# A change to a kernel

A Trainium2 kernel in raw Bass. Each change is traced through the code before it is run; then its result is given, and at the end why.

## The inputs

From the reference program:

~~~python
D_MODEL = 2048
BATCH = 1
SEQ = 512
DEPTH = 1
CHUNK = 64
N_MIXERS = 2
EPS = 1e-6
SSM_EXPAND = 2
D_INNER = SSM_EXPAND * D_MODEL
SSM_HEADDIM = 64
SSM_HEADS = D_INNER // SSM_HEADDIM
SSM_GROUPS = 8
SSM_HEADS_PER_GROUP = SSM_HEADS // SSM_GROUPS
SSM_STATE = 128
SSM_CONV = 4
SSD_CHUNK = CHUNK
CONV_DIM = D_INNER + 2 * SSM_GROUPS * SSM_STATE
SSM_IN = D_INNER + CONV_DIM + SSM_HEADS
DT_MIN = 1e-3
DT_MAX = 1e-1
POOL_EXPAND = 2
D_POOL = POOL_EXPAND * D_MODEL
POOL_WINDOWS = (2, 4, 8, 16)
POOL_GROUPS = len(POOL_WINDOWS)
POOL_GROUP_DIM = D_POOL // POOL_GROUPS
D_MIX = D_MODEL
D_RNN = D_MIX // 2
RNN_BLOCKS = 16
RNN_BLOCK = D_RNN // RNN_BLOCKS
CONV_WIDTH = 4
LRU_C = 8.0
MLA_HEADS = 8
QK_NOPE = 128
QK_ROPE = 64
V_HEAD = 128
D_ATT = MLA_HEADS * V_HEAD
Q_LORA = 512
KV_LORA = 512
ROPE_THETA = 10000.0
Q_BLOCK = 128
IN_SPLITS = (D_RNN, D_RNN, Q_LORA, KV_LORA, QK_ROPE, D_ATT)
D_IN = D_RNN + D_RNN + Q_LORA + KV_LORA + QK_ROPE + D_ATT
ADA_SCALE = 0.5
def setup_inputs(seed=0):
    out = dict(first_inputs(seed))
    for name, value in second_inputs(seed + 1).items():
        if name != "x":
            out[name + "_2"] = value
    return out
def setup_inputs(seed=0):
    import zlib
    import numpy as np
    out = dict(_drawn_inputs(seed))
    spreads = {}
    factors = {'ssm_conv_b': 5.634,
     'b_ada_2': 5.668,
     'conv_b_2': 8.0,
     'b_rg_a_2': 200.0,
     'b_rg_x_2': 64.0,
     'q_a_norm_2': 8.0,
     'w_uq_2': 3.723,
     'kv_a_norm_2': 8.0,
     'q_norm_nope_2': 8.0,
     'q_norm_rope_2': 8.0,
     'k_norm_nope_2': 8.0,
     'k_norm_rope_2': 8.0,
     'w_rg_a_2': 2.772}
    for name, (base, spread) in spreads.items():
        noise = np.random.default_rng([zlib.crc32(name.encode()), seed]).standard_normal(out[name].shape)
        drawn = base * np.exp(spread * noise) if base else spread * noise
        out[name] = __import__('jax').numpy.asarray(drawn.astype(out[name].dtype))
    for name, factor in factors.items():
        out[name] = (out[name] * factor).astype(out[name].dtype)
    return out
~~~

## The kernel

This version passes the check below. Parts that the changes do not touch are left out, as marked.

~~~python
from contextlib import ExitStack
import numpy as np
import concourse.bass as bass
from concourse import mybir
F32 = mybir.dt.float32
F32R = mybir.dt.float32r
I32 = mybir.dt.int32
ALU = mybir.AluOpType
ACT = mybir.ActivationFunctionType
AX_X = mybir.AxisListType.X
P = 128
SEQ = 512
NT = SEQ // P
# ... lines 14 to 46 left out
ATT_HEADS = 8
NOPE, ROPE, VH = 128, 64, 128
QH = NOPE + ROPE
PAIRS = ATT_HEADS // 2
# ... lines 51 to 71 left out
U_OUT2 = U_PAIR + PAIRS * 4
U_END = U_OUT2 + OUT_PANELS * OUT2_UPP
def landed_before(unit):
    return L_OUT1 + (unit - U_OUT1) // RING + (unit > U_OUT1)
LRU_STEPS = 18
ROUND = 1.5 * 2 ** 23
PI32 = 3.1415925
TURN = (6.28125, 2.0 ** -9 - 2.0 ** -16, 2 * np.pi - 6.28125 - 2.0 ** -9 + 2.0 ** -16)
X_BANKS = 6
X_EARLY = 5
LAST_SCAN = (1, 2, 4, 5, 7, 8, 10, 11, 13)
ADA_AT = 6
LAST_X1 = (OUT_PANELS - 1) * TCOL
GATE_BANKS = (2, 3, 6, 7)
# ... lines 86 to 100 stand in the diff
    def done(self, instruction):
        instruction.then_inc(self.sem, 1)
        self.n += 1
    def wait(self, behind=0):
        self.eng.wait_ge(self.sem, self.base + (self.n - behind))
    def enter(self, g, per):
        self.base = (g - 1) * per
        self.first = self.n
    def leave(self, times, per):
        assert self.n - self.first == per, (self.n - self.first, per)
        self.n = self.first + times * per
        self.base = 0
def columns(ap, start, size):
    return ap[:, bass.ds(start, size)]
def build_program(nc, x, ln_g, final_g, ssm_w_in, ssm_conv_w, ssm_conv_b, ssm_dt_bias, ssm_a_log, ssm_d,
                  ssm_norm_g, ssm_w_out, c_2, positions_2, w_ada_2, b_ada_2, w_in_2, conv_w_2, conv_b_2,
                  w_rg_a_2, b_rg_a_2, w_rg_x_2, b_rg_x_2, lru_lambda_2, q_a_norm_2, w_uq_2, kv_a_norm_2,
                  w_ukv_2, q_norm_nope_2, q_norm_rope_2, k_norm_nope_2, k_norm_rope_2, w_out_2, inv_freq, out):
    ctx = ExitStack()
    with ctx:
# ... lines 121 to 125 left out
        def sb(name, shape, dt=F32, scope=ctx):
            return scope.enter_context(nc.sbuf_tensor(name, shape, dt))
# ... lines 128 to 131 left out
        ps = ctx.enter_context(nc.psum_tensor("ps", [P, 8, 512], F32))
# ... lines 133 to 137 left out
        cols = sb("cols", [P, 4 * P])
        ysq = sb("ysq", [P, SEQ])
# ... lines 140 to 144 left out
        x1_part = sb("x1_part", [P, 2, NT])
# ... lines 146 to 197 left out
        rope_t = sb("rope_t", [P, 2, NT, ROPE // 2])
        lconst = sb("lconst", [P, 8, RNN_BLOCKS])
        kr_tok = sb("kr_tok", [P, NT, ROPE])
# ... lines 201 to 229 left out
        scope_a = ExitStack()
        c_hi = sb("c_hi", [P, 2 * LORA_KB, SEQ], F32R, scope_a)
# ... lines 232 to 236 left out
        yh_lo = sb("yh_lo", [P, RNN_BLOCKS, SEQ], F32R, scope_a)
# ... lines 238 to 240 left out
        xo = sb("xo", [P, NT, TCOL], F32, scope_a)
        kv_odd = sb("kv_odd", [P, NT, 2, NOPE + VH], F32, scope_a)
        kv_tok = (kv_even, kv_odd)
        scope_q = ExitStack()
        pt_even = sb("pt_even", [P, NT, SEQ], F32, scope_q)
        scope_q.close()
        oo = sb("oo", [P, NT, TCOL], F32, scope_a)
        pt_odd = sb("pt_odd", [P, NT, SEQ], F32, scope_a)
        pt = (pt_even, pt_odd)
        prob = [sb(f"prob{i}", [P, (3 + i // 2) * P], F32, scope_a) for i in range(NT)]
        ident_r = sb("ident_r", [P, P], F32R, scope_a)
        mask_r = sb("mask_r", [P, P], F32R, scope_a)
        qt = sb("qt", [P, 2, SEQ], F32, scope_a)
        kt = sb("kt", [P, 2, SEQ], F32, scope_a)
        qpt = sb("qpt", [P, SEQ], F32, scope_a)
        kpt = sb("kpt", [P, SEQ], F32, scope_a)
# ... lines 257 to 264 stand in the diff
        nrs, ratio = (ysq[:, 48 + k * 8:56 + k * 8].rearrange("p (t h) -> p t h", t=NT) for k in range(2))
        sm = ysq[:, 64:96].rearrange("p (k n) -> p k n", k=4)
        scope_a.close()
        scope2.close()
        latent_sq = (gd_sq[:], gr[:, 3, :])
        def y2_block(b, low):
            if b < RNN_BLOCKS:
                return (c_hi, c_lo)[low][:, b, :]
            return (yh_hi, yh_lo)[low][:, b - RNN_BLOCKS, :]
        scope_e = ExitStack()
        x1t = sb("x1t", [P, NT, D], F32, scope_e)
        xh = sb("xh", [P, NT, D], F32, scope_e)
        scope_e.close()
        scope_e2 = ExitStack()
# ... lines 279 to 285 left out
        invf = sb("invf", [P, ROPE // 2], F32, scope_e2)
        ra = [ysq[:, i * P:(i + 1) * P].rearrange("p (t n) -> p t n", t=NT) for i in range(3)]
        le = [ysq[:, 3 * P + i * RNN_BLOCKS:3 * P + (i + 1) * RNN_BLOCKS] for i in range(4)]
# ... lines 289 to 295 left out
        root_asked = sem("root_asked")
        root_done = sem("root_done")
# ... lines 298 to 391 left out
        gains_landed = sem("gains_landed")
# ... lines 393 to 412 left out
        pe_turned = sem("pe_turned")
        qk_ready = sem("qk_ready")
# ... lines 415 to 421 left out
        head_read = sem("head_read")
# ... lines 423 to 450 left out
        def _(sp):
# ... lines 452 to 474 left out
            def load_dt():
                sp.dma_start(dt_raw[:], w_in_rows[:, :, D_INNER + CONV_DIM:]).then_inc(dt_landed, 16)
                sp.dma_start(bias_b[:], ssm_dt_bias[0].partition_broadcast(P)).then_inc(dt_landed, 16)
                sp.dma_start(alog_b[:], ssm_a_log[0].partition_broadcast(P)).then_inc(dt_landed, 16)
# ... lines 479 to 565 left out
            sp.dma_start(gateb[:], final_g.partition_broadcast(P)).then_inc(gateb_landed, 16)
# ... lines 567 to 589 left out
            sp.dma_start(invf[:], inv_freq.partition_broadcast(P)).then_inc(rope_in_landed, 16)
            sp.wait_ge(x1g_ready, NT * OUT_PANELS)
            sp.dma_start(gateb[:], b_ada_2[0, 2 * D:].partition_broadcast(P)).then_inc(gateb_landed, 16)
# ... lines 593 to 598 left out
            for u in range(KR_UNITS):
                load(U_KR + u - RING + 1, u, unit_ap(w_raw, u, ROPE),
                     w2_rows[:, u * UKT:(u + 1) * UKT, COL_KR:COL_KR + ROPE])
# ... lines 602 to 605 left out
            with sp.Fori(0, PAIRS) as i:
# ... lines 607 to 635 left out
        def _(pool):
# ... lines 637 to 651 left out
            st.done(nc.gpsimd.memset(ysq[:], 0.0))
# ... lines 653 to 658 left out
            def load_cs(g, c):
                src = cs_rows[bass.ds(g * HPG, HPG), c * Q:(c + 1) * Q]
                pool.dma_start(csb[:, c % 2, :, :], src.partition_broadcast(P)).then_inc(csb_landed[c % 2], 16)
# ... lines 662 to 685 left out
                        pool.wait_ge(ysq_summed, 1)
                    pool.wait_ge(y_stored, g * 16)
                    pool.sem_inc(yt_free, 1)
            walk(pool, body)
            pool.wait_ge(h_lo_ready, KB)
            pool.wait_ge(x1_free, 16 * (OUT_PANELS + 1))
            st.done(nc.gpsimd.memset(wblk[:], 0.0))
            st.wait()
            pool.sem_inc(gates_free, 1)
            def load_gates(j):
                pool.wait_ge(gates_free, j + 1)
                for kind, w in enumerate((w_rg_a_2, w_rg_x_2)):
                    for h in range(2):
# ... lines 699 to 713 stand in the diff
                                    pattern=[[-1, P]], channel_multiplier=1).then_inc(mask_ready, 1)
            pool.wait_ge(gains_landed, 64)
# ... lines 716 to 722 stand in the diff
                pool.wait_ge(tile_read, g * 8 + NT)
                parts = [q_tok[:, :, :, NOPE + k * ROPE // 2:NOPE + (k + 1) * ROPE // 2] for k in range(2)]
                for k in range(4):
                    st.done(nc.gpsimd.tensor_tensor(
                        rt[k][:], parts[k % 2],
                        turn_q[:, k, :, :].unsqueeze(2).broadcast_to([P, NT, 2, ROPE // 2]), ALU.mult))
                st.wait()
                if g:
                    pool.wait_ge(pe_turned, g + 1)
                else:
                    pool.wait_ge(kpe_turned, 1)
                nc.gpsimd.tensor_tensor(qpe[:, :, :, 0:ROPE // 2], rt[0][:], rt[1][:], ALU.subtract)
                nc.gpsimd.tensor_tensor(qpe[:, :, :, ROPE // 2:], rt[2][:], rt[3][:], ALU.add
                                        ).then_inc(rope_turned, 1)
        @block.scalar
        def _(act):
            act.wait_ge(rows_zeroed, 1)
            for at, gain in ((ROW_LN, ln_g[0]), (ROW_CONV_W[0], ssm_conv_w[0, 0]), (ROW_CONV_W[1], ssm_conv_w[0, 1]),
                             (ROW_QA, q_a_norm_2[0]), (ROW_KVA, kv_a_norm_2[0])):
                src = gain.rearrange("(b c) -> b c", c=P)
                act.dma_start(vrows[at:at + src.shape[0], 0, :], src).then_inc(gain_rows_landed, 16)
            act.wait_ge(consts_made, 1)
            nc.scalar.activation(th_c[:], ones[:, 0:KB], ACT.Sqrt)
            def x_std(t):
                act.wait_ge(dve_step, 2 * t + 1)
                nc.scalar.activation(xrs[:, t:t + 1], xrs[:, t:t + 1], ACT.Sqrt).then_inc(root_done, 1)
# ... lines 749 to 755 left out
            def hi(g, u):
# ... lines 757 to 763 left out
                nc.scalar.activation(w_hi[:, s, :], w_raw[:, s, :], ACT.Copy).then_inc(hi_ready, 1)
            act.wait_ge(cols_ready, 1)
            for kb in range(KB):
                if kb % UKT == 0:
                    hi(0, kb // UKT)
                if kb == 3 * UKT:
                    act.wait_ge(cols_ready, 2)
                    nc.scalar.activation(th_c[:], cols[:, ROW_C:ROW_C + KB], ACT.Tanh, scale=0.5
                                         ).then_inc(c_tanh_ready, 1)
                act.wait_ge(x_turned, kb + 1)
                nc.scalar.activation(hn_hi[:, kb, :], ps[:, 2 + kb % X_BANKS, :], ACT.Copy,
                                     scale=cols[:, ROW_LN + kb:ROW_LN + kb + 1]).then_inc(hn_hi_ready, 1)
            act.wait_ge(consts_made, 2)
            def dt_hi():
                act.wait_ge(dt_landed, 16 * 4)
                nc.scalar.activation(dt_w[:, :, 0, :], dt_raw[:], ACT.Copy).then_inc(dt_w_ready, 1)
# ... lines 780 to 787 left out
            def take_raw(g, j):
# ... lines 789 to 792 left out
                nc.scalar.activation(xraw[:, 2 * j:2 * j + 2, 3:], ps[:, b:b + 2, :], ACT.Copy
# ... lines 794 to 873 left out
            def split_hi(unit, slot, landed):
                act.wait_ge(raw_landed[slot], landed * 16)
                act.wait_ge(unit_used, unit - RING + 1)
                nc.scalar.activation(w_hi[:, slot, :], w_raw[:, slot, :], ACT.Copy).then_inc(hi_ready, 1)
# ... lines 878 to 880 left out
            def y_hi(j):
                for b in (2 * j, 2 * j + 1):
# ... lines 883 to 886 left out
                    nc.scalar.activation(y_block(b, 0), y_in[:, j % 2, b % 2, :], ACT.Copy,
                                         scale=cols[:, ROW_NORM + b:ROW_NORM + b + 1]).then_inc(y_hi_ready, 1)
# ... lines 889 to 897 left out
            act.wait_ge(root_asked, 1)
            nc.scalar.activation(yrs, yrs, ACT.Sqrt).then_inc(root_done, 1)
            def x1_squares(i):
                for t in range(NT):
# ... lines 902 to 906 left out
                    nc.scalar.activation(ysq[:], x1p[:, t, :], ACT.Square, accum_out=x1_part[:, 0, t:t + 1]
# ... lines 908 to 910 left out
                for t in range(NT):
                    if t:
                        act.wait_ge(x1g_squared, i * NT + t)
                    nc.scalar.activation(ysq[:], x1p[:, t, :], ACT.Square, accum_out=x1_part[:, 1, t:t + 1]
                                         ).then_inc(x1g_squared, 1)
            def x1_last_squares():
                i = OUT_PANELS - 1
                for t in range(NT):
# ... lines 919 to 922 left out
                    nc.scalar.activation(ps[:, 4, :], x1p[:, t, :], ACT.Square, accum_out=x1_part[:, 0, t:t + 1]
# ... lines 924 to 926 left out
                    nc.scalar.activation(ps[:, 5, :], xh[:, t, LAST_X1:], ACT.Square, accum_out=x1_part[:, 1, t:t + 1]
# ... lines 928 to 939 left out
            act.wait_ge(root_asked, 2)
            for r in (x1rr, x1rs):
                nc.scalar.activation(r, r, ACT.Sqrt).then_inc(root_done, 1)
            act.wait_ge(x1_rms_ready, 1)
            for t in (2, 3):
                nc.scalar.activation(xh[:, t, 0:TCOL], x1t[:, t, 0:TCOL], ACT.Copy, scale=x1rr[:, t:t + 1]
# ... lines 946 to 953 left out
            def make_h_hi(kb):
                act.wait_ge(h_mod_ready, kb + 1)
                nc.scalar.activation(h_hi[:, kb, :], h_mod[:, kb % 4, :], ACT.Copy).then_inc(h_hi_ready, 1)
# ... lines 957 to 968 left out
            for u in range(UPP):
                if u == UPP - 1:
                    for n in range(2):
# ... lines 972 to 975 left out
                        nc.scalar.activation(xr[:, n, :], ps[:, n, :], ACT.Copy).then_inc(f_bank_freed, 1)
# ... lines 977 to 984 left out
            def kr_hi(u):
                act.wait_ge(raw_landed[u], (landed_before(U_KR) + 1) * 16)
                act.wait_ge(unit_used, U_KR + u - RING + 1)
                nc.scalar.activation(unit_ap(w_hi, u, 2 * ROPE)[:, :, 0:ROPE], unit_ap(w_raw, u, ROPE), ACT.Copy
                                     ).then_inc(hi_ready, 1)
            def make_c_hi(b):
                at = b + ROW_QA
                nc.scalar.activation(c_hi[:, bass.ds(b, 1), :].rearrange("p o n -> p (o n)"),
                                     qkvc[:, bass.ds(b, 1), :].rearrange("p o n -> p (o n)"), ACT.Copy,
                                     scale=cols[:, bass.ds(at, 1)]).then_inc(c_hi_ready, 1)
            def panels(part, unit, count, dst, lru=None, first=0):
                with act.Fori(first, count) as i:
                    for u in range(UPP):
# ... lines 998 to 1000 left out
                        if u == UPP - 1:
                            act.wait_ge(f_bank_done, i + (part * 4 + 1))
                            nc.scalar.activation(dst[:, bass.ds(i * 2, 1), :], ps[:, 0:1, :], ACT.Copy
                                                 ).then_inc(f_bank_freed, 1)
                            act.wait_ge(unit_used, i * UPP + (unit + UPP))
                            nc.scalar.activation(dst[:, bass.ds(i * 2 + 1, 1), :], ps[:, 1:2, :], ACT.Copy
                                                 ).then_inc(f_bank_freed, 1)
                            if lru is not None:
                                act.wait_ge(var_ready, i + (lru + 1))
                                nc.scalar.activation(lt[4][:], lt[4][:], ACT.Sqrt).then_inc(dev_ready, 1)
# ... lines 1011 to 1044 left out
            act.wait_ge(root_asked, 3)
            nc.scalar.activation(small[:, 12:24], small[:, 12:24], ACT.Sqrt).then_inc(root_done, 1)
# ... lines 1047 to 1050 left out
            act.wait_ge(gains_landed, 64)
            act.wait_ge(latent_rms_ready, 1)
            def read_tile(g, t):
# ... lines 1054 to 1058 left out
                if t < 4:
# ... lines 1060 to 1063 left out
                    nc.scalar.activation(q_tok[:, t, :, :].rearrange("p h n -> p (h n)"), acc, ACT.Copy,
                                         scale=rsq[:, t:t + 1])
                    nc.scalar.activation(q_sq[:, t, :, :].rearrange("p h n -> p (h n)"), acc, ACT.Square,
                                         scale=rsq[:, t:t + 1]).then_inc(tile_read, 1)
                else:
                    r = rskv[:, t - 4:t - 3]
                    nc.scalar.activation(kv_tok[g % 2][:, t - 4, :, :].rearrange("p h n -> p (h n)"),
                                         ps[:, bank, :], ACT.Copy, scale=r)
                    keys = ps[:, bank, :].rearrange("p (h n) -> p h n", h=2)[:, :, 0:NOPE]
                    nc.scalar.activation(k_sq[:, t - 4, :, :], keys, ACT.Square, scale=r).then_inc(tile_read, 1)
            def pair_hi(n):
                split_hi(U_PAIR + n, n % RING, landed_before(U_PAIR) + 1 + n // RING)
            def make_y2_hi(b):
                src = xr[:, b, :] if b < RNN_BLOCKS else ga[:, b - RNN_BLOCKS, :]
                if b >= RNN_BLOCKS:
                    act.wait_ge(head_read, b - RNN_BLOCKS + 1)
# ... lines 1080 to 1093 stand in the diff
                for h, bank in enumerate(K_BANKS):
# ... lines 1095 to 1101 stand in the diff
                g = p + 1
                cur = g < PAIRS
                for k in range(8):
                    if cur and k in (2, 4, 6):
                        for t in range(k + 1, min(k + 3, 8)):
                            read_tile(g, t)
                    if cur and k == 6:
                        pair_hi(g * 4 + 6)
                    h, qb = head_and_rows(k)
                    n = (qb + 1) * P
                    act.wait_ge(max_ready, p * 8 + k + 1)
                    if p or k >= 4:
                        act.wait_ge(prob_turned, p * 8 + k - 3)
                    nc.scalar.activation(prob[k % 4][:, 0:n], ps[:, score_bank(p, k), 0:n], ACT.Exp,
                                         bias=sm[:, 1, k:k + 1], scale=nrs[:, qb, h:h + 1],
                                         accum_out=sm[:, 2, k:k + 1]).then_inc(exp_ready, 1)
                    if k == 0:
                        if p:
                            act.wait_ge(head_read, p * 2)
                        nc.scalar.activation(gth[:], ga[:, 2 * p:2 * p + 2, :], ACT.Tanh, scale=0.5
                                             ).then_inc(ga_tanh_ready, 1)
                    if cur and k in (2, 3):
                        pair_hi(g * 4 + 2 + k)
# ... lines 1125 to 1133 stand in the diff
                if cur:
                    turned(g)
            for t in range(4):
                read_tile(0, t)
            for n in range(4, 6):
                pair_hi(n)
            for t in range(4, 8):
                read_tile(0, t)
            for n in range(6, 8):
                pair_hi(n)
            act.wait_ge(mask_ready, 1)
            nc.scalar.activation(ident_r[:], ident[:], ACT.Copy)
            nc.scalar.activation(mask_r[:], maskn[:], ACT.Copy).then_inc(mask_ready, 1)
            turned(0)
            for p in range(PAIRS):
                scores(p)
            pair_hi(PAIRS * 4 + 7)
            for b in range(KB - 2, KB):
                make_y2_hi(b)
# ... lines 1153 to 1170 left out
        def _(dve):
# ... lines 1172 to 1175 left out
            def x_recip(t):
                dve.wait_ge(root_done, t + 1)
# ... lines 1178 to 1187 left out
            nc.vector.tensor_copy(cols[:, 0:P], ps[:, 7, 0:P]).then_inc(cols_ready, 1)
# ... lines 1189 to 1193 left out
            def conv_and_c():
                dve.wait_ge(cols_ready, 2)
                for k in range(TAPS + 1):
                    at = ROW_CONV_W[k] if k < TAPS else ROW_CONV_B
                    st.done(nc.vector.tensor_scalar(convc[:, k, :], cols[:, at:at + CONV_BLOCKS], 0.5, None,
                                                    ALU.mult))
                dve.wait_ge(c_tanh_ready, 1)
                st.done(nc.vector.scalar_tensor_tensor(silu_c[:], th_c[:], 1.0, cols[:, ROW_C:ROW_C + KB],
# ... lines 1202 to 1210 left out
            for kb in range(KB):
                if kb % UKT == 0:
                    lo(0, kb // UKT)
                if kb == 2 * UKT:
                    dve.wait_ge(cols_turned, 2)
                    nc.vector.tensor_copy(cols[:, P:], ps[:, 6, P:]).then_inc(cols_ready, 1)
                dve.wait_ge(hn_hi_ready, kb + 1)
                nc.vector.scalar_tensor_tensor(hn_lo[:, kb, :], ps[:, 2 + kb % X_BANKS, :],
                                               cols[:, ROW_LN + kb:ROW_LN + kb + 1],
# ... lines 1220 to 1232 left out
            def dt_abs():
# ... lines 1234 to 1236 left out
                st.done(nc.vector.tensor_tensor(v[:], sums[:, :, 0, :], bias_b[:].unsqueeze(1).broadcast_to(
# ... lines 1238 to 1320 left out
            def y_add(gq, half):
                parts = ([seg[:, 0:4, :].rearrange("p r q -> p (r q)"), seg[:, 4:8, :].rearrange("p r q -> p (r q)")],
                         [xdt[:].rearrange("p r d -> p (r d)"), xw[:].rearrange("p r d -> p (r d)")])[half]
                dve.wait_ge(y_part_squared, gq * 3 + (3 if half else 1))
                if half:
                    st.wait()
                for acc, part in zip((ysq, ysq_b), parts):
                    st.done(nc.vector.tensor_tensor(acc[:], acc[:], part, ALU.add))
            def chunk_prepare(gp, c):
# ... lines 1330 to 1342 left out
                st.done(nc.vector.tensor_tensor(
                    xdt[:], ps[:, 4, :].rearrange("p (r d) -> p r d", r=HPG),
                    gprep[:, c, :].unsqueeze(2).broadcast_to([P, HPG, HD]), ALU.mult))
                st.wait()
                dve.wait_ge(we_ready, n)
                st.done(nc.vector.tensor_tensor(xw[:], xdt[:], we[:, 0:HPG].unsqueeze(2).broadcast_to([P, HPG, HD]),
                                                ALU.mult))
                dve.wait_ge(decay_ready, n)
                nc.vector.tensor_tensor(seg[:], seg[:], cbm[:].unsqueeze(1).broadcast_to([P, HPG, Q]), ALU.mult
                                        ).then_inc(chunk_mid, 1)
                if c:
                    dve.wait_ge(in_decay_ready, gp * 3 + c)
                    nc.vector.tensor_tensor(csb[:, s, :, :], csb[:, s, :, :],
                                            bct[:, 1, c * Q:(c + 1) * Q].unsqueeze(1).broadcast_to([P, HPG, Q]),
                                            ALU.mult).then_inc(c_decayed, 1)
            def chunk_collect(gp, c):
# ... lines 1359 to 1362 left out
                elif c < NQ - 1:
                    st.done(nc.vector.tensor_tensor(
                        state[:], state[:], we[:, HPG:].unsqueeze(2).broadcast_to([P, HPG, HD]), ALU.mult))
# ... lines 1366 to 1442 left out
            def y_lo(j):
                for b in (2 * j, 2 * j + 1):
                    dve.wait_ge(y_hi_ready, b + 1)
                    nc.vector.scalar_tensor_tensor(y_block(b, 1), y_in[:, j % 2, b % 2, :],
                                                   cols[:, ROW_NORM + b:ROW_NORM + b + 1],
# ... lines 1448 to 1452 left out
            for j in range(len(LAST_SCAN), Y_HALF):
                if j == Y_HALF // 2 + 2:
# ... lines 1455 to 1457 left out
                    st.done(nc.vector.tensor_tensor(ysq[:], ysq[:], gz[:, 0, :], ALU.add))
                    st.done(nc.vector.tensor_tensor(ysq_b[:], ysq_b[:], gz[:, 1, :], ALU.add))
                    st.wait()
                    nc.vector.tensor_tensor(ysq[:], ysq[:], ysq_b[:], ALU.add).then_inc(y_squared, 1)
# ... lines 1462 to 1464 left out
            mean_eps(yrs, ps[:, 4, 0:NT], D_INNER, 4 * EPS).then_inc(root_asked, 1)
            dve.wait_ge(root_done, NT + 1)
# ... lines 1467 to 1491 left out
            def x1_sum(i):
                dve.wait_ge(x1g_squared, i * NT + NT)
                for k, s_ in enumerate((x1ss, x1gs)):
                    part = x1_part[:, k, :]
# ... lines 1496 to 1506 left out
            def ada_cols(k):
# ... lines 1508 to 1510 left out
                nc.vector.scalar_tensor_tensor(col, ps[:, 7, k * KB:(k + 1) * KB], float(k), cols[:, at:at + KB], ALU.add, ALU.add
# ... lines 1512 to 1527 left out
            st.done(nc.vector.tensor_tensor(x1ss, x1ss, x1_part[:, 0, :], ALU.add))
# ... lines 1529 to 1532 left out
            st.done(nc.vector.tensor_tensor(x1gs, x1gs, x1_part[:, 1, :], ALU.add))
            st.wait()
            nc.vector.scalar_tensor_tensor(x1rr, x1gs, 1.0 / D, x1rr, ALU.mult, ALU.add).then_inc(root_asked, 1)
            ada_cols(1)
            dve.wait_ge(root_done, NT + 2)
# ... lines 1538 to 1550 left out
            for kb in range(KB):
                if kb == 4:
                    dve.wait_ge(root_done, NT + 3)
# ... lines 1554 to 1565 left out
            for j, b in enumerate(GATE_BANKS):
# ... lines 1567 to 1570 left out
            for k in range(TAPS):
                st.done(nc.vector.tensor_copy(lconst[:, k, :], cols[:, ROW_CONV2_W + 8 * k:ROW_CONV2_W + 8 * k + 8]))
            st.done(nc.vector.tensor_copy(lconst[:, 4, :], cols[:, ROW_CONV2_B:ROW_CONV2_B + 8]))
            for k, at in ((5, ROW_RG_A), (6, ROW_RG_X)):
                st.done(nc.vector.tensor_scalar(lconst[:, k, :], cols[:, at:at + 8], 0.5, None, ALU.mult))
            lam = cols[:, ROW_LRU:ROW_LRU + 8]
# ... lines 1577 to 1622 left out
            def kr_lo(u):
                dve.wait_ge(hi_ready, U_KR + u + 1)
                w = unit_ap(w_hi, u, 2 * ROPE)
                nc.vector.tensor_tensor(w[:, :, ROPE:], unit_ap(w_raw, u, ROPE), w[:, :, 0:ROPE].bitcast(F32),
                                        ALU.subtract).then_inc(lo_ready, 1)
            def make_c_lo(b):
# ... lines 1629 to 1631 left out
                nc.vector.scalar_tensor_tensor(c, src, cols[:, bass.ds(at, 1)], hi_.bitcast(F32),
# ... lines 1633 to 1710 left out
            nc.vector.tensor_copy(ysq[:], ps[:, 2, :]).then_inc(kr_taken, 1)
# ... lines 1712 to 1718 left out
            kr_sq = ysq[:, 0:NT * ROPE].rearrange("p (t n) -> p t n", t=NT)
# ... lines 1720 to 1723 left out
            st.done(mean_eps(krs, krs, ROPE))
# ... lines 1725 to 1727 left out
            dve.sem_inc(root_asked, 1)
            panels(U_GA, 3, 4, first=2)
            dve.wait_ge(root_done, NT + 4)
# ... lines 1731 to 1735 left out
            def rotate(dst, src):
                cos, sin = (rope_t[:, k, :, :] for k in range(2))
                temps = [kt[:, 0, k * P:(k + 1) * P].rearrange("p (t n) -> p t n", t=NT) for k in range(4)]
                lo_, hi_ = src[..., 0:ROPE // 2], src[..., ROPE // 2:ROPE]
                for a, (h_, c_) in zip(temps, ((lo_, cos), (hi_, sin), (lo_, sin), (hi_, cos))):
                    st.done(nc.vector.tensor_tensor(a, h_, c_, ALU.mult))
                st.wait()
                for d in dst:
                    st.done(nc.vector.tensor_tensor(d[..., 0:ROPE // 2], temps[0], temps[1], ALU.subtract))
                    last = nc.vector.tensor_tensor(d[..., ROPE // 2:ROPE], temps[2], temps[3], ALU.add)
                    if d is not dst[-1]:
                        st.done(last)
                return last
            dve.wait_ge(gains_landed, 64)
            st.done(nc.vector.tensor_tensor(kr_tok[:], kr_tok[:], krs.unsqueeze(2).broadcast_to([P, NT, ROPE]),
# ... lines 1751 to 1757 stand in the diff
                split_lo(U_PAIR + n, n % RING)
            def q_sums(g):
                dve.wait_ge(tile_read, g * 8 + NT)
                st.done(nc.vector.tensor_reduce(nrm[:, 0, :, :], q_sq[:, :, :, 0:NOPE], AX_X, ALU.add))
                st.done(nc.vector.tensor_reduce(nrm[:, 1, :, :], q_sq[:, :, :, NOPE:], AX_X, ALU.add))
            def k_sums(g):
                dve.wait_ge(tile_read, g * 8 + 8)
                st.done(nc.vector.tensor_reduce(nrm[:, 2, :, :], k_sq[:], AX_X, ALU.add))
                st.wait()
                st.done(mean_eps(nrm[:, 0, :, :], nrm[:, 0, :, :], NOPE))
                st.done(mean_eps(nrm[:, 1, :, :], nrm[:, 1, :, :], ROPE))
                st.done(mean_eps(nrm[:, 2, :, :], nrm[:, 2, :, :], NOPE))
                st.wait()
                dve.sem_inc(root_asked, 1)
            def by_head(ap, n):
                return ap.rearrange("p t h -> p (t h)").unsqueeze(2).broadcast_to([P, 2 * NT, n])
            def norms(g):
                dve.wait_ge(root_done, g + (NT + 5))
                st.done(nc.vector.reciprocal(nri[:], nrm[:]))
                st.wait()
                st.done(nc.vector.tensor_scalar(nrs[:], nri[:, 0, :, :], SM_SCALE, None, ALU.mult))
                st.done(nc.vector.tensor_tensor(ratio[:], nrm[:, 0, :, :], nri[:, 1, :, :], ALU.mult))
# ... lines 1780 to 1783 left out
            def scale_qpe(g):
                dve.wait_ge(rope_turned, g + 1)
                v_ = qpe[:].rearrange("p t h n -> p (t h) n")
                nc.vector.tensor_tensor(v_, v_, by_head(ratio[:], ROPE), ALU.mult).then_inc(qpe_scaled, 1)
# ... lines 1788 to 1808 left out
            def head_out(p, h):
                dve.wait_ge(head_summed, p * 2 + h + 1)
                nc.vector.scalar_tensor_tensor(ga[:, p * 2 + h, :], ps[:, 7, :], 0.5, gth[:, h, :], ALU.mult, ALU.mult
                                               ).then_inc(head_read, 1)
            def make_y2_lo(b):
                src = xr[:, b, :] if b < RNN_BLOCKS else ga[:, b - RNN_BLOCKS, :]
                dve.wait_ge(y2_hi_ready, b + 1)
                nc.vector.tensor_tensor(y2_block(b, 1), src, y2_block(b, 0).bitcast(F32), ALU.subtract
                                        ).then_inc(y2_lo_ready, 1)
            def scores(p):
                g = p + 1
                cur = g < PAIRS
                row_max(p, 0)
                row_max(p, 1)
                scale_prob(p, 0)
                dve.wait_ge(ga_tanh_ready, p + 1)
                st.done(nc.vector.scalar_tensor_tensor(gth[:], gth[:], 1.0, ga[:, 2 * p:2 * p + 2, :],
# ... lines 1826 to 1832 stand in the diff
                scale_prob(p, 2)
                if cur:
                    q_sums(g)
                else:
                    make_y2_lo(6)
                    make_y2_lo(7)
                scale_prob(p, 3)
                keep_prob(p, 0)
                if cur:
                    pair_lo(g * 4 + 4)
                else:
                    pair_lo(PAIRS * 4 + 4)
                keep_prob(p, 1)
                if cur:
                    pair_lo(g * 4 + 5)
                else:
                    make_y2_lo(8)
                    make_y2_lo(9)
                row_max(p, 4)
                row_max(p, 5)
                scale_prob(p, 4)
                keep_prob(p, 2)
# ... lines 1855 to 1866 stand in the diff
                scale_prob(p, 6)
                keep_prob(p, 5)
                scale_prob(p, 7)
                if not cur:
                    pair_lo(PAIRS * 4 + 6)
                keep_prob(p, 6)
# ... lines 1873 to 1887 stand in the diff
                pair_lo(n)
            dve.wait_ge(kpe_turned, 1)
            nc.vector.tensor_copy(kpt[:], ps[:, 5, :]).then_inc(kpt_ready, 1)
            k_sums(0)
            for n in range(6, 8):
                pair_lo(n)
            norms(0)
            scale_k(0)
            scale_qpe(0)
            for p in range(PAIRS):
                scores(p)
            dve.sem_inc(z_bank_freed, NT)
            for b in range(KB - 2, KB):
                make_y2_lo(b)
# ... lines 1902 to 1929 left out
        def _(pe):
# ... lines 1931 to 2101 left out
            for u in range(len(LAST_SCAN), OUT1_UPP):
                if u == Y_HALF // TKT + 3:
                    pe.wait_ge(y_squared, 2)
                    for t in range(NT):
                        mm = nc.tensor.matmul(ps[:, 4, t:t + 1], ysq[:, t * P:(t + 1) * P], ones[:, 0:1],
# ... lines 2107 to 2162 left out
            for j, b in enumerate(GATE_BANKS):
# ... lines 2164 to 2191 left out
            for u in range(KR_UNITS):
                pe.wait_ge(lo_ready, U_KR + u + 1)
                for k in range(UKT):
                    kb = u * UKT + k
                    w = unit_ap(w_hi, u, 2 * ROPE)[:, k, :]
                    if kb == 0:
                        nc.tensor.matmul(ps[:, 2, :], w, h_hi[:, kb, :], start=True, stop=False)
                    mm = nc.tensor.matmul(ps[0:ROPE, 2, :], w[:, 0:ROPE], h_lo[:, kb, :], start=False, stop=False)
# ... lines 2200 to 2202 left out
            def turn_kr():
                pe.wait_ge(kr_taken, 1)
                for t in range(NT):
                    mm = nc.tensor.transpose(ps[:, 7, t * P:(t + 1) * P], ysq[:, t * P:(t + 1) * P], ident[:])
# ... lines 2207 to 2251 left out
            def score(p, j):
                if j == 0:
                    pe.wait_ge(qk_ready, 5 * p + 5)
                behind = 2 if p == PAIRS - 1 else 3
                n = (j + 1) * P
                at = slice(j * P, n)
                banks = [score_bank(p, 2 * j + h) for h in range(2)]
                for h, bank in enumerate(banks):
                    if 2 * j + h >= behind:
                        pe.wait_ge(exp_ready, p * 8 + 2 * j + h - behind + 1)
                    nc.tensor.matmul(ps[:, bank, 0:n], qt[:, h, at], kt[:, h, 0:n], start=True, stop=False)
                    nc.tensor.matmul(ps[:, bank, j * P:n], ident_r[:], mask_r[:], start=False, stop=False)
                for h, bank in enumerate(banks):
                    rows = slice(h * ROPE, (h + 1) * ROPE)
                    nc.tensor.matmul(ps[:, bank, 0:n], qpt[rows, at], kpt[rows, 0:n], start=False, stop=True
                                     ).then_inc(scored, 1)
# ... lines 2268 to 2274 stand in the diff
                    mm = nc.tensor.transpose(ps[:, turn_bank(p, j), kb * P:(kb + 1) * P],
                                             prob[j % 4][:, kb * P:(kb + 1) * P], ident[:])
                mm.then_inc(prob_turned, 1)
            def head_sum(p, h):
                pe.wait_ge(pt_ready, p * 8 + h + 7)
                if p or h:
                    pe.wait_ge(head_read, p * 2 + h)
                for kb in range(NT):
                    mm = nc.tensor.matmul(ps[:, 7, kb * P:], kv_tok[p % 2][:, kb, h, NOPE:], pt[h][:, kb, kb * P:],
                                          start=kb == 0, stop=kb == NT - 1)
                mm.then_inc(head_summed, 1)
            def turn_q_tok(g):
                pe.wait_ge(tile_read, g * 8 + NT)
                if g:
                    pe.wait_ge(exp_ready, g * 8 - 1)
                for h, bank in enumerate(Q_BANKS):
                    for t in range(NT):
                        mm = nc.tensor.transpose(ps[:, bank, t * P:(t + 1) * P], q_tok[:, t, h, 0:NOPE], ident[:])
                mm.then_inc(q_turned, 1)
            def turn_k_tok(g):
                pe.wait_ge(kv_normed, g + 1)
                if g:
                    pe.wait_ge(exp_ready, g * 8)
                pe.wait_ge(qk_ready, 5 * g + 1)
                for h, bank in enumerate(K_BANKS):
                    for t in range(NT):
                        mm = nc.tensor.transpose(ps[:, bank, t * P:(t + 1) * P], kv_tok[g % 2][:, t, h, 0:NOPE],
                                                 ident[:])
                mm.then_inc(k_turned, 1)
            def turn_qpe(g):
# ... lines 2305 to 2311 stand in the diff
            def out2_tiles(count):
                for _ in range(count):
                    u, t = next(out2_at)
                    if t == 0:
                        pe.wait_ge(lo_ready, U_OUT2 + u + 1)
                        pe.wait_ge(y2_lo_ready, (u + 1) * TKT)
                    if u == 0 and t == 0:
                        pe.wait_ge(tile_read, PAIRS * 8)
                    at = slice(t * P, (t + 1) * P)
                    for k in range(TKT):
                        w = [r[:, u, k * TCOL:(k + 1) * TCOL] for r in (w_hi, w_lo)]
                        b = u * TKT + k
                        mm = three(ps[:, t, :], y2_block(b, 0)[:, at], y2_block(b, 1)[:, at], *w, b == 0, False)
                    if t == NT - 1:
                        mm.then_inc(unit_used, 1)
            def scores(p):
                g = p + 1
                cur = g < PAIRS
                score(p, 0)
                if cur:
# ... lines 2332 to 2338 stand in the diff
                else:
                    out2_tiles(2)
                turn_prob(p, 0)
                if not cur:
                    out2_tiles(1)
                turn_prob(p, 1)
                if cur:
                    tile(g, 6)
                else:
                    out2_tiles(1)
                score(p, 2)
                turn_prob(p, 2)
                if not cur:
                    out2_tiles(1)
# ... lines 2353 to 2355 left out
                else:
                    out2_tiles(1)
                score(p, 3)
                turn_prob(p, 4)
                if not cur:
                    out2_tiles(1)
                turn_prob(p, 5)
                if g + 1 < PAIRS:
                    tile(g + 1, 0)
                else:
                    out2_tiles(1)
# ... lines 2367 to 2369 left out
                if not cur:
                    out2_tiles(1)
                turn_prob(p, 7)
                if not cur:
                    out2_tiles(1)
                head_sum(p, 0)
                if g + 1 < PAIRS:
                    tile(g + 1, 1)
                else:
                    out2_tiles(1)
                head_sum(p, 1)
                if cur:
                    turn_rest(g)
            def turn_rest(g):
                turn_k_tok(g)
# ... lines 2385 to 2390 stand in the diff
            turn_q_tok(0)
            tile(1, 0)
            tile(1, 1)
            pe.wait_ge(kpt_ready, 1)
            pe.wait_ge(mask_ready, 2)
            turn_rest(0)
            for p in range(PAIRS):
                scores(p)
            def out2_unit(i, u):
                pe.wait_ge(y2_lo_ready, (u + 1) * TKT)
                tok_unit(i * OUT2_UPP + (U_OUT2 + u + 1), u % RING, TCOL,
                         [lambda b: y2_block(b, 0), lambda b: y2_block(b, 1)], u * TKT,
                         u == 0, u == OUT2_UPP - 1,
# ... lines 2404 to 2409 left out
_INS = ["x", "ln_g", "final_g", "ssm_w_in", "ssm_conv_w", "ssm_conv_b", "ssm_dt_bias", "ssm_a_log", "ssm_d",
        "ssm_norm_g", "ssm_w_out", "c_2", "positions_2", "w_ada_2", "b_ada_2", "w_in_2", "conv_w_2", "conv_b_2",
        "w_rg_a_2", "b_rg_a_2", "w_rg_x_2", "b_rg_x_2", "lru_lambda_2", "q_a_norm_2", "w_uq_2", "kv_a_norm_2",
        "w_ukv_2", "q_norm_nope_2", "q_norm_rope_2", "k_norm_nope_2", "k_norm_rope_2", "w_out_2"]
def kernel(**inputs):
# ... lines 2415 to 2418 left out
    steps = np.arange(0, ROPE, 2, dtype=np.float32) / np.float32(ROPE)
# ... lines 2420 to 2426 left out
~~~

## The check

Each version is built for the chip and then run in the instruction-level simulator with its race detector on. The run must end, and the outputs must be finite and agree with the reference within bounds. A version can fail by a data race, a semaphore race, a deadlock, NaN or inf, wrong values, a read of memory that it has not written, or a refusal by the build. The simulator fills memory that was never written with NaN and refuses most reads of bytes that still belong to an earlier tile.

## Change 1, to the kernel above

~~~diff
--- before.py
+++ after.py
@@ -86,15 +86,17 @@
 Z_BANK = (2, 6)
 ADA_SLOTS = (*range(1, 14), 15, 18, 19)
 FIRST_BANKS = (2, 4, 3, 5, 0, 1, 6, 7)
-Q_BANKS, K_BANKS, QPE_BANK = (4, 2), (3, 4), 2
+Q_BANKS, K_BANKS = (4, 2), (3, 4)
 def tile_bank(g, t):
     return t % 2 if g else FIRST_BANKS[t]
 def head_and_rows(k):
     return k % 2, k // 2
+def qpe_bank(g):
+    return 5 if g == PAIRS - 1 else 2
 def score_bank(p, k):
     return 4 + k % 2 if p == PAIRS - 1 else 2 + k % 3
 def turn_bank(p, j):
-    return 6 if p == PAIRS - 1 else 5 + j % 2
+    return 7 - j % 2 if p == PAIRS - 1 else 5 + j % 2
 class Steps:
     def __init__(self, eng, sem):
         self.eng, self.sem, self.n, self.base = eng, sem, 0, 0
@@ -257,8 +259,8 @@
         qpe = sb("qpe", [P, NT, 2, ROPE], F32, scope_a)
         rt = [sb(f"rt{i}", [P, NT, 2, ROPE // 2], F32, scope_a) for i in range(4)]
         turn_q = sb("turn_q", [P, 4, NT, ROPE // 2], F32, scope_a)
-        gain_b = ysq[:, 384:384 + 2 * ROPE]
-        gain_c = sb("gain_c", [P, 2], F32, scope_a)
+        gain_q, gain_k = cols[:, 0:ROPE], cols[:, P:P + ROPE]
+        gain_c = x1_part[:, 0, 0:2]
         maskn = ysq[:, 256:256 + P]
         gth = sb("gth", [P, 2, SEQ], F32, scope_a)
         nrm, nri = (ysq[:, k * 24:(k + 1) * 24].rearrange("p (k t h) -> p k t h", k=3, t=NT) for k in range(2))
@@ -699,15 +701,14 @@
                         pool.dma_start(wblk[h * 64:(h + 1) * 64, kind, h * 64:(h + 1) * 64],
                                        w[0, bass.ds(j * 2 + h, 1), :, :].rearrange("o i j -> (o i) j")
                                        ).then_inc(wblk_landed, 16)
+            for k, gain in enumerate((q_norm_nope_2, k_norm_nope_2)):
+                pool.dma_start(gain_c[:, k:k + 1], gain[0].rearrange("(c o) -> c o", o=1)).then_inc(gains_landed, 16)
+            for at, gain in ((gain_q, q_norm_rope_2), (gain_k, k_norm_rope_2)):
+                pool.dma_start(at, gain[0].partition_broadcast(P)).then_inc(gains_landed, 16)
             with pool.Fori(0, RNN_BLOCKS) as j:
                 load_gates(j)
             pool.wait_ge(unit_used, U_PAIR)
             pool.wait_ge(rnn_done, RNN_BLOCKS)
-            for k, gain in enumerate((q_norm_nope_2, k_norm_nope_2)):
-                pool.dma_start(gain_c[:, k:k + 1], gain[0].rearrange("(c o) -> c o", o=1)).then_inc(gains_landed, 16)
-            for k, gain in enumerate((q_norm_rope_2, k_norm_rope_2)):
-                pool.dma_start(gain_b[:, k * ROPE:(k + 1) * ROPE], gain[0].partition_broadcast(P)
-                               ).then_inc(gains_landed, 16)
             st.done(nc.gpsimd.memset(maskn[:], 0.0))
             st.wait()
             nc.gpsimd.affine_select(out=maskn[:], in_=maskn[:], compare_op=ALU.is_ge, fill=NEG, base=0,
@@ -716,7 +717,7 @@
             for k, (table, half) in enumerate(((0, 0), (1, 1), (1, 0), (0, 1))):
                 st.done(nc.gpsimd.tensor_tensor(
                     turn_q[:, k, :, :], rope_t[:, table, :, :],
-                    gain_b[:, half * ROPE // 2:(half + 1) * ROPE // 2].unsqueeze(1).broadcast_to([P, NT, ROPE // 2]),
+                    gain_q[:, half * ROPE // 2:(half + 1) * ROPE // 2].unsqueeze(1).broadcast_to([P, NT, ROPE // 2]),
                     ALU.mult))
             st.wait()
             for g in range(PAIRS):
@@ -1080,14 +1081,19 @@
                     act.wait_ge(y2_lo_ready, b - RNN_BLOCKS + 1)
                 nc.scalar.activation(y2_block(b, 0), src, ACT.Copy).then_inc(y2_hi_ready, 1)
             def turned(g):
+                def norm_root():
+                    act.wait_ge(root_asked, g + 4)
+                    nc.scalar.activation(nrm[:], nrm[:], ACT.Sqrt).then_inc(root_done, 1)
+                if g == 0:
+                    norm_root()
                 act.wait_ge(q_turned, g + 1)
                 for h, bank in enumerate(Q_BANKS):
                     nc.scalar.activation(qt[:, h, :], ps[:, bank, :], ACT.Copy, scale=gain_c[:, 0:1]
                                          ).then_inc(qk_ready, 1)
                 if g + 1 < PAIRS:
                     read_tile(g + 1, 0)
-                act.wait_ge(root_asked, g + 4)
-                nc.scalar.activation(nrm[:], nrm[:], ACT.Sqrt).then_inc(root_done, 1)
+                if g:
+                    norm_root()
                 if g + 1 < PAIRS:
                     read_tile(g + 1, 1)
                 act.wait_ge(k_turned, g + 1)
@@ -1095,7 +1101,7 @@
                     nc.scalar.activation(kt[:, h, :], ps[:, bank, :], ACT.Copy, scale=gain_c[:, 1:2]
                                          ).then_inc(qk_ready, 1)
                 act.wait_ge(pe_turned, g + 2)
-                nc.scalar.activation(qpt[:], ps[:, QPE_BANK, :], ACT.Copy).then_inc(qk_ready, 1)
+                nc.scalar.activation(qpt[:], ps[:, qpe_bank(g), :], ACT.Copy).then_inc(qk_ready, 1)
                 if g + 1 < PAIRS:
                     read_tile(g + 1, 2)
             def scores(p):
@@ -1125,9 +1131,10 @@
                     if cur and k == 7:
                         pair_hi(g * 4 + 7)
                     if g + 1 == PAIRS and k in (4, 5):
-                        make_y2_hi(k - 4)
-                    if not cur and k < 6:
-                        for b in range(2 * k + 2, 2 * k + 4):
+                        for b in range(2 * k - 8, 2 * k - 6):
+                            make_y2_hi(b)
+                    if not cur and k < 5:
+                        for b in range(2 * k + 4, 2 * k + 6):
                             make_y2_hi(b)
                     if not cur and k in (2, 4, 6):
                         pair_hi(PAIRS * 4 + 3 + k // 2)
@@ -1751,7 +1758,7 @@
                                             ALU.mult))
             st.wait()
             st.done(nc.vector.tensor_tensor(kr_tok[:], kr_tok[:],
-                                            gain_b[:, ROPE:].unsqueeze(1).broadcast_to([P, NT, ROPE]), ALU.mult))
+                                            gain_k.unsqueeze(1).broadcast_to([P, NT, ROPE]), ALU.mult))
             st.wait()
             rotate([qpe[:, :, 0, :], qpe[:, :, 1, :]], kr_tok[:]).then_inc(kpe_ready, 1)
             def pair_lo(n):
@@ -1826,7 +1833,7 @@
                                                        ALU.add, ALU.mult))
                 scale_prob(p, 1)
                 if not cur:
-                    for b in range(2, 6):
+                    for b in range(4, 6):
                         make_y2_lo(b)
                 row_max(p, 2)
                 row_max(p, 3)
@@ -1855,12 +1862,10 @@
                 scale_prob(p, 5)
                 keep_prob(p, 3)
                 if g + 1 == PAIRS:
-                    make_y2_lo(0)
-                    make_y2_lo(1)
+                    for b in range(4):
+                        make_y2_lo(b)
                 if not cur:
                     pair_lo(PAIRS * 4 + 5)
-                    for b in range(10, 14):
-                        make_y2_lo(b)
                 row_max(p, 6)
                 row_max(p, 7)
                 keep_prob(p, 4)
@@ -1873,15 +1878,20 @@
                 keep_prob(p, 7)
                 if cur:
                     k_sums(g)
-                    pair_lo(g * 4 + 6)
+                else:
+                    make_y2_lo(10)
+                    make_y2_lo(11)
                 head_out(p, 0)
                 if cur:
+                    pair_lo(g * 4 + 6)
                     norms(g)
                     scale_k(g)
                     scale_qpe(g)
                     pair_lo(g * 4 + 7)
                 else:
                     pair_lo(PAIRS * 4 + 7)
+                    make_y2_lo(12)
+                    make_y2_lo(13)
                 head_out(p, 1)
             q_sums(0)
             for n in range(4, 6):
@@ -2268,7 +2278,9 @@
             def turn_prob(p, j):
                 qb = head_and_rows(j)[1]
                 pe.wait_ge(prob_ready, p * 8 + j + 1)
-                kept = p * 8 + j - (0 if p == PAIRS - 1 else 1)
+                kept = p * 8 + j - 1
+                if j == 0 and p == PAIRS - 1:
+                    pe.wait_ge(head_read, p * 2)
                 if kept > 0:
                     pe.wait_ge(pt_ready, kept)
                 for kb in range(qb + 1):
@@ -2305,7 +2317,7 @@
                 pe.wait_ge(qpe_scaled, g + 1)
                 pe.wait_ge(qk_ready, 5 * g + 2)
                 for t in range(NT):
-                    mm = nc.tensor.transpose(ps[:, QPE_BANK, t * P:(t + 1) * P],
+                    mm = nc.tensor.transpose(ps[:, qpe_bank(g), t * P:(t + 1) * P],
                                              qpe[:, t, :, :].rearrange("p h n -> p (h n)"), ident[:])
                 mm.then_inc(pe_turned, 1)
             out2_at = iter([(u, t) for u in range(RING) for t in range(NT)])
@@ -2332,7 +2344,7 @@
                     tile(g, 3)
                     tile(g, 4)
                 else:
-                    out2_tiles(3)
+                    out2_tiles(2)
                 score(p, 1)
                 if cur:
                     tile(g, 5)
@@ -2385,6 +2397,8 @@
                 turn_qpe(g)
                 if g + 1 < PAIRS:
                     tile(g + 1, 2)
+                else:
+                    out2_tiles(1)
             for t in range(8):
                 tile(0, t)
             turn_kpe()
~~~

### Trace

1. The hunks, in order.
   - Constants: `QPE_BANK` becomes `qpe_bank(g)`, 5 for g=3 and 2 otherwise. `turn_bank(3, j)` becomes `7 - j % 2`.
   - Buffers: `gain_b` (ysq 384:512) becomes `gain_q` = cols 0:64 and `gain_k` = cols 128:192. `gain_c` becomes `x1_part[:, 0, 0:2]`.
   - Pool: the four gain DMAs move ahead of the `load_gates` loop, and `turn_q` reads `gain_q`.
   - ACT: the norm root of g=0 moves ahead of `q_turned`. qpt reads `qpe_bank(g)`. y2_hi 0..3 fall in p=2 and 4..13 in p=3.
   - DVE: `kr_tok` uses `gain_k`. The y2_lo blocks and `pair_lo(g*4+6)` move.
   - PE: `turn_prob` has new waits, `turn_qpe` a new bank, and one out2 tile moves into `turn_rest(3)`.

2. Do the moved gain DMAs hit live data in cols? Pool has passed `wait_ge(h_lo_ready, KB)`, so the LN and conv reads (`hn_hi`, `hn_lo`, `convc`), y_hi's norm reads and the modulation all precede it.
   - Later readers are the `lconst` copies (CONV2_W, CONV2_B, RG_A, RG_X, LRU) and `make_c_hi` and `make_c_lo` at `b + ROW_QA`.
   - The first row group loads LN (16 rows), two conv taps (6144/128 = 48 each), QA 4 and KVA 4: 120 rows. LN plus tap 0 is exactly 64.
   - The row constants stand in lines left out. Nothing printed puts a live row in 0:64 or 128:192, so this stays a small remaining doubt.

3. Is `x1_part` dead by then? Its last reads are the `x1ss` and `x1gs` sums, before `root_asked` 2. h depends on those, and pool waits for h. The shape [P,2,NT] sliced to [P,2] gives legal `[P,1]` scale operands. Gain DMAs: 4 × 16 = 64, and ACT, DVE and Pool all wait for 64. Dropping the ysq load leaves `maskn` behind `unit_used` and `rnn_done` as before. This closes.

4. Can the early root of g=0 hang? `turned(0)` now waits `root_asked` 4 first.
   - DVE signals it at the end of `k_sums(0)`, which needs tile_read 8 (ACT has issued tiles 0..7), pair_lo 4,5 (hi 4,5 issued earlier) and `kpe_turned`.
   - PE gives `kpe_turned` right after its eight tiles. None of this needs `turned(0)`.
   - The root_done order is still NT+5 for norms(0). No cycle.

5. Is bank 5 free for `turn_qpe(3)`? Its last user is `turn_prob(2,6)`. `head_sum(2,1)` waits `pt_ready` 2·8+8 = 24, so every keep of p=2 has finished. Scores of p=2 use banks 2, 3, 4. The qpt copy reads bank 5, and `score(3,0)`, which writes banks 4 and 5, waits `qk_ready` 20, the increment of that copy. Both directions are ordered.

6. Turn banks at p=3: even j in 7, odd j in 6.
   - j=0: bank 7 was last read by `head_out(2,1)`, and the added `wait_ge(head_read, 6)` covers it; kept = 23.
   - j=1: kept = 24 covers `(2,7)` in bank 6.
   - j=2: kept = 25 means keep 0 has left bank 7. j=7: kept = 30 means keeps 0..5, and keep 5 was bank 6.
   - `head_sum(3,0)` writes bank 7 after `pt_ready` 31, so keep 6 is done. A keep of 7 reads bank 6. No bank conflict. The body of `keep_prob` is left out; it must follow `turn_bank`.

7. Which data do the earlier y2_hi 0..3 overwrite? `y2_block(b,0)` is `c_hi[:, b]` for b<8, the latent that `tile` reads.
   - At p=2, g=3, ACT runs `read_tile(3,3)` and `(3,4)` at k=2. The writes of b=0..3 come at k=4 and 5.
   - Query tiles use latents 0..3 (four 128-row blocks of Q_LORA 512), and the last query tile, 3, is done by then. kv tiles to 7 use 4..7, which are not touched until p=3, after `read_tile(3,7)` at k=6.
   - y2_lo 0..3 follow `y2_hi_ready`, so `c_lo` is safe too. Exactly four blocks are allowed, and four are taken.

8. Do the block counts stay sequential? ACT: p=2 gives 0,1 and 2,3; p=3 gives k=0: 4,5; k=1: 6,7; k=2: 8,9; k=3: 10,11; k=4: 12,13; then 14,15. DVE: 0..3, then 4,5, 6,7, 8,9, 10,11, 12,13, 14,15. No block is missing or doubled.

9. Do the waits inside y2_hi hang? b=13 needs head_read 6, given at the end of p=2, and y2_lo_ready 6, which is lo of b=5 after `scale_prob(3,1)`; that needs only hi 5 from k=0. b=8 at k=2 needs y2_lo 1. Lo 6,7 need hi from k=1; lo 10,11 need k=3. All are met earlier.

10. Out2 tiles. `range(len(LAST_SCAN), OUT1_UPP)` containing `Y_HALF // TKT + 3` fits TKT = 2, so units need y2_lo 2, 4, 6, 8.
    - Tile 1 now runs in `turn_rest(3)`: bank 0, `tile_read` 32 (reached at p=2, k=6), lo of unit 16 (`pair_lo(16)` in p=2), y2_lo 2 from p=2.
    - The next batch is 2 instead of 3, so tile 4 still falls ahead of `turn_prob(3,0)`. Banks 2 and 3 are written after `qk_ready` 20, so ACT's q and k copies are finished.
    - Tile 5 needs y2_lo 4, tile 9 needs 6, and tile 13 needs 8; all precede on DVE.
    - ACT's `pair_hi(20)` at k=2 waits for tile 4, and score(1) before it needs only exp 1 and 2. The total is unchanged.

11. DVE order at the end. With cur: k_sums, head_out(0), pair_lo(g*4+6), norms. `head_sum(p,0)` needs keeps 0..6 and earlier units, not unit g*4+6, so moving `pair_lo` behind is safe. In p=3, lo 10,11 before `head_out(3,0)` depend only on ACT; `pair_lo(23)` still follows `head_out(3,0)`, which releases `head_sum(3,1)`. Lo 12,13 are needed only by out2_unit after scores.

12. Weighing. The riskiest new accesses are y2_hi 0..3 over `c_hi`, closed by `read_tile(3,3)` at k=2, and the bank 7 turn, closed by `head_read` 6. The cols rows are a point resting on unprinted constants. The forecast is a pass.

Verdict before the run: it passes the check (chance of passing: 86 in 100).

### Result

The version passed the check. It also gave the right result on a Trainium2 chip.

## Why change 1 passed

A near version failed with a data race:

~~~text
PsumBankConflict: PSUM bank conflict (core 0): Activation READ(ps) and the earlier PE WRITE(ps) both use PSUM bank 2, partitions 0-31, and nothing orders them: the earlier instruction is PE instruction #8588 and engine Activation is only synchronized with PE instructions through #8582.
Prior Instruction I-10312 :  PE Matmult out=[dt.float32@ps_set+1024:[[4096, 128], [1, 512]]] in=[dt.float32r@w_hi_set+512:[[4096, 128], [1, 512]], dt.float32r@c_lo_set+768:[[4096, 128], [1, 128]]] start_tensor_calc=False stop_tensor_calc=False tile_size=(128, 128) tile_position=(0, 0) 
[cut]
~~~

From that version to this one:

~~~diff
--- before.py
+++ after.py
@@ -87,9 +87,11 @@
 ADA_SLOTS = (*range(1, 14), 15, 18, 19)
 FIRST_BANKS = (2, 4, 3, 5, 0, 1, 6, 7)
-Q_BANKS, K_BANKS, QPE_BANK = (4, 2), (3, 4), 2
+Q_BANKS, K_BANKS = (4, 2), (3, 4)
 def tile_bank(g, t):
     return t % 2 if g else FIRST_BANKS[t]
 def head_and_rows(k):
     return k % 2, k // 2
+def qpe_bank(g):
+    return 5 if g == PAIRS - 1 else 2
 def score_bank(p, k):
     return 4 + k % 2 if p == PAIRS - 1 else 2 + k % 3
@@ -1100,5 +1102,5 @@
                                          ).then_inc(qk_ready, 1)
                 act.wait_ge(pe_turned, g + 2)
-                nc.scalar.activation(qpt[:], ps[:, QPE_BANK, :], ACT.Copy).then_inc(qk_ready, 1)
+                nc.scalar.activation(qpt[:], ps[:, qpe_bank(g), :], ACT.Copy).then_inc(qk_ready, 1)
                 if g + 1 < PAIRS:
                     read_tile(g + 1, 2)
@@ -2316,5 +2318,5 @@
                 pe.wait_ge(qk_ready, 5 * g + 2)
                 for t in range(NT):
-                    mm = nc.tensor.transpose(ps[:, QPE_BANK, t * P:(t + 1) * P],
+                    mm = nc.tensor.transpose(ps[:, qpe_bank(g), t * P:(t + 1) * P],
                                              qpe[:, t, :, :].rearrange("p h n -> p (h n)"), ident[:])
                 mm.then_inc(pe_turned, 1)
~~~

The tightest place is the output tile this change adds right after `turn_qpe(3)`. At p=2, g+1 equals PAIRS, so two `else: out2_tiles(1)` branches in `scores(2)` have already taken (0,0) and (0,1). The call in `turn_rest(3)` therefore takes (0,2) and writes `ps[:, 2, :]`. PE reaches `wait_ge(qk_ready, 20)` only later, in `score(3, 0)`, so nothing holds that tile behind ACT's qpt copy. `qpe_bank(3)` = 5 puts the copy in another bank. Bank 2's second query half is safe through `wait_ge(qk_ready, 5 * g + 2)`. Bank 5 is free because `head_sum` waited for `pt_ready`.

The near version kept QPE_BANK 2. Its message names a PE write at ps+1024 (bank 2), with c_lo+768 (block 1, token tile 2) and w_hi+512: the third tile. PE #8588 is six past #8582, matching six matmuls after the last turn. The ACT read is likely the qpt copy, which waits only for `pe_turned`.

The code decides the missing order. The Trainium skill supplies the bank rule: two engines in one bank and quadrant at once collide on trn2. Before the change, bank 2's tile ran after `score(3, 0)`, behind `qk_ready` 20. The near version on a chip: not run.

The trace in hindsight. The pass was forecast, but the deciding hazard was missed. Step 5 closed bank 5 correctly without asking why the bank moved.

Step 10 is false: "Tile 1 now runs in turn_rest(3)", bank 0. Two tiles run in `scores(2)`, so it is the third, (0,2), in bank 2. Also false there: "Banks 2 and 3 are written after `qk_ready` 20". Bank 2 is written before that wait; only bank 3 follows it. The same miscount makes "score(1) before it" false: tile 4 is (0,3), the first of the two tiles drawn right after `score(3, 0)`, so it runs ahead of `score(3, 1)`.

Step 12 names other accesses as riskiest.

Step 2 rested on left-out row constants, step 6 on the unprinted `keep_prob` body, step 7 on the unprinted `tile` body. The pass leaves no failure there under the check; the chip result was right too.

To carry over. When work drawn from a shared iterator moves ahead of a semaphore wait, count every earlier draw, including else branches of the preceding trip, to find its PSUM bank, then check that bank against copies the wait used to protect.
